# A change to a kernel

A Trainium2 kernel in Tile for eight cores. Each change is traced through the code before it is run; then its result is given, and at the end why.

## The inputs

From the reference program:

~~~python
D_MODEL = 1024
BATCH = 1
SEQ = 512
DEPTH = 2
HEAD_DIM = 64
MOBA_HEADS = D_MODEL // (2 * HEAD_DIM)
MOBA_BLOCK = 256
MOBA_TOPK = 3
NSA_HEADS = D_MODEL // (2 * HEAD_DIM)
NSA_KV_GROUPS = 2
NSA_HEADS_PER_GROUP = NSA_HEADS // NSA_KV_GROUPS
NSA_CMP_BLOCK = 32
NSA_CMP_STRIDE = 16
NSA_CMP_HIDDEN = 256
NSA_SLC_BLOCK = 64
NSA_TOPN = 16
NSA_WINDOW = 512
NSA_FORCE_SCORE = 1e6
FOX_HEADS = D_MODEL // HEAD_DIM
D_FF = 4 * D_MODEL
REL_BUCKETS = 32
REL_MAX_DISTANCE = 1024
QUERY_BLOCK = 128
SEQ_ALIGN = MOBA_BLOCK
RMS_EPS = 1e-5
NEG_INF = -1e30
MOBA_W = MOBA_HEADS * HEAD_DIM
NSA_W = NSA_HEADS * HEAD_DIM
NSA_KV_W = NSA_KV_GROUPS * HEAD_DIM
EVEN_SPLITS = (MOBA_W, MOBA_W, MOBA_W, NSA_W) + (NSA_KV_W,) * 6 + (3 * NSA_HEADS,)
EVEN_IN = sum(EVEN_SPLITS)
FOX_W = FOX_HEADS * HEAD_DIM
ODD_SPLITS = (FOX_W, FOX_W, FOX_W, FOX_HEADS)
ODD_IN = sum(ODD_SPLITS)
N_BIAS_HEADS = MOBA_HEADS + NSA_HEADS
kernel_name = 'moba_nsa_fox_hybrid_trunk'
def setup_float32(seed: int = 0) -> dict:
    key = jax.random.key(0)
    ks = jax.random.split(key, 20)
    f32 = jnp.float32
    def nrm(k, shape, scale):
        return jax.random.normal(k, shape, f32) * scale
    n_even = (DEPTH + 1) // 2
    n_odd = DEPTH // 2
    cmp_in = NSA_CMP_BLOCK * HEAD_DIM
    return {
        'x': nrm(ks[0], (BATCH, SEQ, D_MODEL), 1.0),
        'rel_bias': nrm(ks[1], (REL_BUCKETS, N_BIAS_HEADS), 0.5),
        'mix_norm': 1.0 + nrm(ks[2], (DEPTH, D_MODEL), 0.02),
        'mlp_norm': 1.0 + nrm(ks[3], (DEPTH, D_MODEL), 0.02),
        'even_w_in': nrm(ks[4], (n_even, D_MODEL, EVEN_IN), D_MODEL ** -0.5),
        'even_w_out': nrm(ks[5], (n_even, MOBA_W + NSA_W, D_MODEL), (MOBA_W + NSA_W) ** -0.5),
        'cmp_pos_k': nrm(ks[6], (n_even, NSA_CMP_BLOCK, HEAD_DIM), 0.2),
        'cmp_pos_v': nrm(ks[7], (n_even, NSA_CMP_BLOCK, HEAD_DIM), 0.2),
        'cmp_k_w1': nrm(ks[8], (n_even, cmp_in, NSA_CMP_HIDDEN), cmp_in ** -0.5),
        'cmp_k_w2': nrm(ks[9], (n_even, NSA_CMP_HIDDEN, HEAD_DIM), NSA_CMP_HIDDEN ** -0.5),
        'cmp_v_w1': nrm(ks[10], (n_even, cmp_in, NSA_CMP_HIDDEN), cmp_in ** -0.5),
        'cmp_v_w2': nrm(ks[11], (n_even, NSA_CMP_HIDDEN, HEAD_DIM), NSA_CMP_HIDDEN ** -0.5),
        'odd_w_in': nrm(ks[12], (n_odd, D_MODEL, ODD_IN), D_MODEL ** -0.5),
        'odd_b_forget': 3.0 + nrm(ks[13], (n_odd, FOX_HEADS), 0.5),
        'odd_w_out': nrm(ks[14], (n_odd, FOX_W, D_MODEL), FOX_W ** -0.5),
        'mlp_w1': nrm(ks[15], (DEPTH, D_MODEL, D_FF), D_MODEL ** -0.5),
        'mlp_w2': nrm(ks[16], (DEPTH, D_FF, D_MODEL), D_FF ** -0.5),
        'final_norm': 1.0 + nrm(ks[17], (D_MODEL,), 0.02),
    }
def setup_float32(seed=0):
    import zlib
    import numpy as np
    out = dict(_drawn_inputs(seed))
    spreads = {}
    factors = {'mix_norm': 5.896, 'cmp_pos_k': 8.0, 'final_norm': 2.875}
    for name, (base, spread) in spreads.items():
        noise = np.random.default_rng([zlib.crc32(name.encode()), seed]).standard_normal(out[name].shape)
        drawn = base * np.exp(spread * noise) if base else spread * noise
        out[name] = __import__('jax').numpy.asarray(drawn.astype(out[name].dtype))
    for name, factor in factors.items():
        out[name] = (out[name] * factor).astype(out[name].dtype)
    return out
def setup_inputs():
    return {k: jnp.asarray(v).astype(jnp.bfloat16) for k, v in setup_float32(0).items()}
~~~

## The kernel

This version passes the check below. Parts that the changes do not touch are left out, as marked.

~~~python
import math
import numpy as np
import ml_dtypes
import concourse.bass as bass
from concourse import mybir
BF = mybir.dt.bfloat16
I32 = mybir.dt.int32
F32 = mybir.dt.float32
ALU = mybir.AluOpType
AF = mybir.ActivationFunctionType
AX = mybir.AxisListType
G8 = [list(range(8))]
NEG = -1e30
EPS = 1e-5
ALL8 = ("core_a", "core_b", "hbm")
ORD = {mybir.EngineType.PE, mybir.EngineType.DVE, mybir.EngineType.Activation}
QUAD = ("core_b", "hbm")
def input_shard_spec():
    return {
        "even_w_out": (None, None, ALL8),
        "odd_w_out": (None, None, ALL8),
        "mlp_w1": (None, None, ALL8),
        "mlp_w2": (None, ALL8, None),
        "mlp_norm": (None, ALL8),
        "cmp_k_w1": (None, None, QUAD),
        "cmp_v_w1": (None, None, QUAD),
        "cmp_k_w2": (None, QUAD, None),
        "cmp_v_w2": (None, QUAD, None),
    }
def _bucket(d):
    if d < 16:
        return d
    b = 0
    while (d ** 8) >= (16 ** 8) * (2 ** (3 * (b + 1))):
        b += 1
    return min(16 + b, 31)
def kernel(tc, ins, outs):
    nc = tc.nc
    out = outs[0]
    v, s, te, gp, sy = nc.vector, nc.scalar, nc.tensor, nc.gpsimd, nc.sync
# ... lines 41 to 48 left out
    with cpool as cp, wpool as wp, w3pool as w3, ppool as pp, pspool as pS:
        T = lambda name, shape, dt=BF, tag=None: cp.tile(shape, dt, name=name, tag=tag or name)
        W = lambda tag, shape, dt=F32: (w3 if tag in ("nm", "P", "pts", "L", "rl") else wp).tile(shape, dt, name=tag, tag=tag)
        PS = lambda tag, shape, dt=F32: (pS if tag == "mm" else pp).tile(shape, dt, name=tag, tag=tag)
        def bcast_all(dst, src, pattern, kind="repeat", stream=None):
            with tc.collective(replica_groups=G8, shared_outs=[dst], sems=1, stream=stream) as cc:
                (recv,) = cc.sems
                inc = cc.remote_dma_broadcast_einops(dst, src, remote_sem=recv, **{kind: pattern})
                cc.wait_inc(recv, inc, acquire=[dst])
        eye = np.eye(128, dtype=np.float32)
        cm = np.where(np.arange(128)[None, :] > np.arange(128)[:, None], NEG, 0.0).astype(np.float32)
# ... lines 60 to 70 left out
        ident, anti, cmask = con[:, 0:128], con[:, 128:256], con[:, 256:384]
# ... lines 72 to 91 left out
        for dst, sec in ((wq[:, :, 0:64], 0), (wq[:, :, 64:128], 3), (wv[:, :, 0:64], 2)):
            sy.dma_start(out=dst, in_=winp[:, :, bass.ds(pid * 64 + 512 * sec, 64)])
        sy.dma_start(out=wv[:, :, 64:67], in_=winp[:, :, bass.ds(pid * 3 + 2816, 3)])
        fd = nc.dram_tensor("fd", [2, 1024], BF, kind="Internal")
# ... lines 96 to 99 left out
        def warm0(n):
            ps = PS("o", [128, 512])
            for _ in range(n):
                te.matmul(ps[:], wsrc[:, 0:128], wsrc[:], start=True, stop=True)
        warm0(7)
        with tc.manual_schedule(engines=ORD):
# ... lines 106 to 123 left out
            def rstd_of(r, ssq, n, recip=False):
                t0 = W("rst", [128, 4])
                v.tensor_scalar(t0[:, 0:n], ssq, 1.0 / 1024, EPS, ALU.mult, ALU.add)
                if recip:
                    v.reciprocal(r, t0[:, 0:n])
                else:
                    s.activation(t0[:, 0:n], t0[:, 0:n], AF.Ln)
                    s.activation(r, t0[:, 0:n], AF.Exp, scale=-0.5)
            def to_bc(cols, n):
                ps = PS("o", [128, 512])
                for i in range(n):
                    te.transpose(ps[:, i * 128:(i + 1) * 128], cols[:, i:i + 1].to_broadcast([128, 128]), identf[:])
                return ps[:, 0:n * 128]
            junk = T("junk", [128, 1024], tag="fin0")
            ssq = T("ssq", [128, 4], F32)
            def sqr(i):
                s.activation(junk[:], xt(i), AF.Square, accum_out=ssq[:, i:i + 1])
# ... lines 141 to 154 left out
            oh_lo = T("oh_lo", [128, 8, 128])
            def x_chunk(c, mid=None):
                pt = PS("pt" if c % 2 else "mm", [128, 512], BF)
                for i in range(4):
                    te.transpose(pt[:, i * 128:(i + 1) * 128], xt(i)[:, c * 128:(c + 1) * 128], ident)
                if c == 0:
                    v.tensor_scalar_mul(xh(c), pt[:], g0f[:, c:c + 1])
                else:
                    s.activation(xh(c), pt[:], AF.Copy, scale=g0f[:, c:c + 1])
                if mid is not None:
                    mid()
                v.scalar_tensor_tensor(xl(c), pt[:], g0f[:, c:c + 1], xh(c), ALU.mult, ALU.subtract)
            rst0 = T("rst0", [128, 4], F32)
            def rs_a():
                v.tensor_scalar(rst0[:], ssq[:], 1.0 / 1024, EPS, ALU.mult, ALU.add)
                s.activation(rst0[:], rst0[:], AF.Ln)
            def own_half(h_, lo):
                if lo:
                    v.tensor_copy(oh_lo[:, h_ * 4:h_ * 4 + 4], xls[h_][:, :, bass.ds(j4 * 128, 128)])
                else:
                    gp.tensor_copy(oh_hi[:, h_ * 4:h_ * 4 + 4], xhs[h_][:, :, bass.ds(j4 * 128, 128)])
# ... lines 176 to 193 left out
            kps = PS("mm", [128, 512])
            def k_mm(part, c, lo):
                te.matmul(kps[:], wk[:, c], part(c), start=(c == 0 and not lo), stop=(c == 7 and lo))
            own_ps = [PS("mm", [128, 512]) for _ in range(3)]
            def own_mm(gi, part, c, lo):
                l_, r_ = (w6[gi][:, c], part[:, c]) if gi < 2 else (part[:, c], w6[2][:, c])
                te.matmul(own_ps[gi][:, 0:128], l_, r_, start=(c == 0 and not lo), stop=(c == 7 and lo))
            def own_ev(gi):
                if gi < 2:
                    v.tensor_mul(kf[:, gi], own_ps[gi][:, 0:128], own(rs0_bc))
                else:
                    v.tensor_scalar_mul(kf[:, gi], own_ps[gi][:, 0:128], rso[:, 0:1])
# ... lines 206 to 271 left out
            def comp_kc():
                e0 = kve[0][:].rearrange("p r (a b) -> p r a b", a=2)
                for a in range(2):
                    gp.tensor_copy(kc2[:, a].rearrange("p (r b) -> p r b", r=4), e0[:, bass.ds(grp * 4, 4), a, :])
            def comp_kv(first):
                e1 = kve[1][:].rearrange("p r (a b) -> p r a b", a=4)
                def kcp(dst, off, a):
                    for h_ in range(2):
                        gp.tensor_copy(dst[h_ * 64:h_ * 64 + 64, a].rearrange("p (r b) -> p r b", r=4), e1[off:off + 64, bass.ds(grp * 4, 4), a * 2, :])
# ... lines 281 to 290 left out
            def comp_pos():
                ptp = PS("pt", [128, 512], BF)
                te.transpose(ptp[:, 0:32], pos_t[:], ident[0:32, 0:32])
                v.tensor_copy(posT[:], ptp[:, 0:32])
            def comp_const():
                cps = PS("o", [128, 512])
                for p in range(32):
                    te.matmul(cps[:, 0:1], w1c(p), posT[:, p:p + 1], start=(p == 0), stop=(p == 31))
                v.tensor_copy(cpos[:], cps[:, 0:1])
# ... lines 300 to 315 left out
            def comp_send():
                c2 = PS("o", [128, 512])
                te.matmul(c2[:, 0:31], w2k[:], hdh[:], start=True, stop=False, skip_group_check=True)
                te.matmul(c2[:, 0:31], w2k[:], hdl[:], start=False, stop=False, skip_group_check=True)
                te.matmul(c2[0:31, 32:96], hdh[:], w2v[:], start=False, stop=False, skip_group_check=True)
                te.matmul(c2[0:31, 32:96], hdl[:], w2v[:], start=False, stop=True, skip_group_check=True)
                s.copy(cs[:, 0:31], c2[:, 0:31])
                s.copy(cs[0:31, 32:96], c2[0:31, 32:96])
                bcast_all(ce[:], cs[:], "R p f -> S p R f")
            def comp_recv():
                csum = T("csum", [128, 96], F32)
                v.tensor_reduce(csum[:], ce[:, bass.ds(grp * 4, 4), :].rearrange("p r f -> p f r"), AX.X, ALU.add)
                v.tensor_copy(kch[:], csum[:, 0:32])
                v.tensor_tensor(kcl[:], csum[:, 0:32], kch[:], ALU.subtract)
                v.tensor_copy(vch[:], csum[0:32, 32:96])
                v.tensor_tensor(vcl[:], csum[0:32, 32:96], vch[:], ALU.subtract)
# ... lines 332 to 341 left out
            qps = PS("mm", [128, 512])
            def q_pass(part, lo):
                for c in range(8):
                    te.matmul(qps[:], wq[:, c], part(c), start=(c == 0 and not lo), stop=(c == 7 and lo))
# ... lines 346 to 355 left out
            def hold(tile_ap, src_ap, e=None):
                (e or gp).tensor_copy(tile_ap, src_ap)
            def load_mlp(l, held, part=None, e=None):
                w1_ = ins["mlp_w1"][l].rearrange("(c p) n -> p c n", p=128)
                if part == 1:
# ... lines 361 to 393 left out
            def v_tile(i):
                ps = PS("mm", [128, 512])
                n = 0
                for part in (xh, xl):
                    for c in range(8):
                        te.matmul(ps[:, 0:67], part(c)[:, i * 128:(i + 1) * 128], wv[:, c], start=(n == 0), stop=(n == 15))
                        n += 1
                return ps
            def v_ev(i, ps):
                s.activation(vmh[:, i], ps[:, 0:64], AF.Copy, scale=rs0[:, i:i + 1])
                v.scalar_tensor_tensor(vml[:, i], ps[:, 0:64], rs0[:, i:i + 1], vmh[:, i], ALU.mult, ALU.subtract)
                v.tensor_scalar(gz[:, i], ps[:, 64:67], rs0[:, i:i + 1], -80.0, ALU.mult, ALU.max)
# ... lines 406 to 418 left out
        def hold_m2():
            held1 = ce[0:1, 0, 0:1]
            load_mlp(0, held1, 1)
            prep1(held1)
        o0 = T("o0", [128, 4, 128], F32)
        cnt = [0]
        class Unit:
            def __init__(self, nk, pieces, vals, fin, gcol=None):
                self.nk, self.pieces, self.vals, self.fin, self.gcol = nk, pieces, vals, fin, gcol
                self.S = None
            def a1(self, n):
                self.S, self.done = PS("mm", [128, 512]), 0
                self.more(n)
            def more(self, n):
                nk, S, last = self.nk, self.S, len(self.pieces) - 1
                for k in range(self.done, n):
                    lt, (ra_, c0) = self.pieces[k]
                    te.matmul(S[:, 0:nk] if c0 is None else S[:, c0:nk], lt, ra_, start=(k == 0), stop=(k == last))
                self.done = n
            def a(self):
# ... lines 439 to 441 left out
                S = self.S
# ... lines 443 to 463 left out
            def g(self):
                if self.gcol is not None:
                    s.activation(self.rl[:], self.rl[:], AF.Copy, scale=self.gcol)
            def c(self):
                O = PS("o", [128, 512])
                kr = min(self.nk, 128)
                for n_, (k, va) in enumerate(self.vals):
                    te.matmul(O[:, 0:64], self.pts[0:kr, k * 128:(k + 1) * 128], va, start=(n_ == 0), stop=(n_ == len(self.vals) - 1))
                self.fin(O[:, 0:64], self.rl)
        pend = []
        def push(u, cp=None):
            if len(pend) >= 3:
                pend[-3].b(cp)
            u.a()
            if len(pend) >= 3:
                pend[-3].g()
            pend.append(u)
            if len(pend) >= 5:
                pend.pop(0).c()
        def flush():
            todo = [u for u in pend[-3:]]
            for u, cp in zip(todo, (s.copy, v.tensor_copy, v.tensor_copy)):
                u.b(cp)
                u.g()
                if len(pend) > 0:
                    pend.pop(0).c()
            while pend:
                pend.pop(0).c()
        def fin0(i, u):
            def fin(O, rl):
                if u == 0:
                    v.tensor_scalar_mul(o0[:, i, 0:64], O, rl[:])
                elif u == 1:
                    v.tensor_scalar(o0[:, i, 64:128], O, rl[:], gate[:, i, u:u + 1], ALU.mult, ALU.mult)
                else:
                    v.scalar_tensor_tensor(o0[:, i, 64:128], O, rl[:], o0[:, i, 64:128], ALU.mult, ALU.add)
            return fin
        def unit0(i, u):
            nk = (i + 1) * 128
            qs = slice(i * 128, nk)
            b0 = (3 - i) * 128
            if u == 3:
                return Unit(31, [(qn[:, qs], (kch[:, 0:31], None)), (qn[:, qs], (kcl[:, 0:31], None)),
                                 (anti, (strips[1][:, b0 + 31:b0 + 31 + 481:16], None))],
                            [(0, vch[0:31]), (0, vcl[0:31])], fin0(i, u), gate[:, i, 3:4])
            q2, kh, kl, st, vh, vl, vo = (
                (qm, kmh[:, 0:nk], kml[:, 0:nk], 0, vmh, vml, None),
                (qn, ks2[:, 0, 0:nk], ks2[:, 1, 0:nk], 1, vv2[:, 0], vv2[:, 1], 0),
                (qn, kw2[:, 0, 0:nk], kw2[:, 1, 0:nk], 1, vv2[:, 0], vv2[:, 1], 64))[u]
            vals = [(k, vp[:, k] if vo is None else vp[:, k * 128 + vo:k * 128 + vo + 64]) for k in range(i + 1) for vp in (vh, vl)]
            return Unit(nk, [(q2[:, qs], (kh, None)), (q2[:, qs], (kl, None)), (anti, (strips[st][:, b0:b0 + nk], None))],
                        vals, fin0(i, u), gate[:, i, 2:3] if u == 2 else None)
        h1 = T("h1", [128, 512], F32)
        gmf = T("gmf", [128, 2], F32)
        g1f = T("g1f", [128, 1], F32)
        def out0_a(hf):
            ohl = W("ohl", [128, 2, 2, 128], BF)
            v.tensor_copy(ohl[:, 0], o0[:, hf * 2:hf * 2 + 2])
            v.tensor_tensor(ohl[:, 1], o0[:, hf * 2:hf * 2 + 2], ohl[:, 0], ALU.subtract)
            return ohl
        def out0_t(ohl):
            osend = W("osend", [128, 2, 256], BF)
            pt = PS("pt", [128, 512], BF)
            for hl in range(2):
                for i in range(2):
                    te.transpose(pt[:, (hl * 2 + i) * 128:(hl * 2 + i + 1) * 128], ohl[:, hl, i], ident)
            v.tensor_copy(osend[:].rearrange("p a b -> p (a b)"), pt[:])
            return osend
        def out0_x(hf, osend):
            oe = T(f"oe{hf}", [128, 8, 512], tag=f"b8{hf}")
            bcast_all(oe[:], osend[:].rearrange("p a b -> p (a b)"), "R p f -> S p R f", stream=hf)
            return oe
        def out0_mm(hf, oe, ps, rr):
            for r in rr:
                for hl in range(2):
                    te.matmul(ps[:, 0:256], wo0[:, r], oe[:, r, hl * 256:(hl + 1) * 256], start=(r == 0 and hl == 0), stop=False, skip_group_check=True)
        def out0_end(hf, ps):
            for i in range(2):
                te.matmul(ps[:, i * 128:(i + 1) * 128], xres[:, hf * 2 + i], ident, start=False, stop=(i == 1), skip_group_check=True)
            hs = W("hs", [128, 256], BF)
            s.activation(hs[:], ps[:, 0:256], AF.Copy, scale=gmf[:, 0:1])
            sq = W("sq", [128, 256])
            s.activation(sq[:], ps[:, 0:256], AF.Square)
            v.tensor_copy(h1[:, hf * 256:hf * 256 + 256], ps[:, 0:256])
            return hs, sq
        def sq_of(hf, h):
            tk = slice(hf * 256, hf * 256 + 256)
            sq = W("sq", [128, 256])
            s.activation(sq[:], h[:, tk], AF.Square)
            return sq
        def sq_sums(hf, h):
            return sq_add(sq_of(hf, h))
        def sq_add(sq):
            sps = PS("o", [128, 512])
            for i in range(2):
                te.matmul(sps[:, i:i + 1], sq[:, i * 128:(i + 1) * 128], onesf[:, 0:1], start=True, stop=True)
            return sps
        def hs_of(hf, h, gcol):
            hs = W("hs", [128, 256], BF)
            v.tensor_scalar_mul(hs[:], h[:, hf * 256:hf * 256 + 256], gcol)
            return hs
        def send_h(tag, hf, h, gcol, with_sq, src=None):
            tk = slice(hf * 256, hf * 256 + 256)
            hs = W("hs", [128, 256], BF)
            if src is None:
                v.tensor_scalar_mul(hs[:], h[:, tk], gcol)
            else:
                s.activation(hs[:], src, AF.Copy, scale=gcol)
            return send_go(tag, hf, hs, sq_out(sq_sums(hf, h)))
        def sq_out(sps):
            sqs = W("sqs", [128, 2])
            v.tensor_copy(sqs[:], sps[:, 0:2])
            return sqs
        def send_go(tag, hf, hs, sqs):
            he = T(f"he{tag}{hf}", [128, 8, 256], tag=("hem" if tag[0] == "m" else "heb") + str(hf))
            sqe = T(f"sqe{tag}{hf}", [128, 8, 2], F32)
            with tc.collective(replica_groups=G8, shared_outs=[he[:], sqe[:]], sems=2, stream=hf) as cc:
                r0_, r1_ = cc.sems
                i0 = cc.remote_dma_broadcast_einops(he[:], hs[:], remote_sem=r0_, repeat="R p f -> S p R f")
                i1 = cc.remote_dma_broadcast_einops(sqe[:], sqs[:], remote_sem=r1_, repeat="R p f -> S p R f")
                cc.wait_inc(r0_, i0, acquire=[he[:]])
                cc.wait_inc(r1_, i1, acquire=[sqe[:]])
            return he, sqe
        def sq_tot(sqe):
            t = W("sst", [128, 2])
            v.tensor_reduce(t[:], sqe[:].rearrange("p r f -> p f r"), AX.X, ALU.add)
            return t
        def mlp_r2(hf, t):
            r2 = T(f"r2_{hf}", [128, 2], F32)
            rstd_of(r2[:], sq_tot(t)[:], 2, recip=True)
            r2bc = T(f"r2bc_{hf}", [128, 256], F32)
            s.copy(r2bc[:], to_bc(r2, 2))
            return r2, r2bc
        def mlp_up(l, hf, he, mps=(0, 1), a=None):
            if a is None:
                a = T(f"a{l}{hf}", [128, 4, 256], tag=f"a{hf}")
            for mp in mps:
                zp = PS("mm", [128, 512])
                for m in range(2):
                    for c in range(8):
                        te.matmul(zp[:, m * 256:(m + 1) * 256], m1(l, c)[:, (mp * 2 + m) * 128:(mp * 2 + m + 1) * 128], he[:, c],
                                  start=(m == 0 and c == 0), stop=(m == 1 and c == 7), skip_group_check=True)
                rz = W("rz", [128, 512], BF)
                s.activation(rz[:], zp[:], AF.Relu)
                v.tensor_mul(a[:, mp * 2:mp * 2 + 2].rearrange("p a b -> p (a b)"), rz[:], rz[:])
            return a
        def up_piece(l, he, a, mp, m, zp):
            for c in range(8):
                te.matmul(zp[:, m * 256:(m + 1) * 256], m1(l, c)[:, (mp * 2 + m) * 128:(mp * 2 + m + 1) * 128], he[:, c],
                          start=(m == 0 and c == 0), stop=(m == 1 and c == 7), skip_group_check=True)
        def up_act(a, mp, zp):
            rz = W("rz", [128, 512], BF)
            s.activation(rz[:], zp[:], AF.Relu)
            v.tensor_mul(a[:, mp * 2:mp * 2 + 2].rearrange("p a b -> p (a b)"), rz[:], rz[:])
        def mlp_down(l, hf, a):
            snd = T(f"snd{l}{hf}", [128, 8, 256], tag=f"snd{hf}")
            for mp in range(4):
                yp = PS("mm", [128, 512])
                for m in range(2):
                    for k in range(4):
                        te.matmul(yp[:, m * 256:(m + 1) * 256], m2[l][:, k, (mp * 2 + m) * 128:(mp * 2 + m + 1) * 128], a[:, k],
                                  start=(m == 0 and k == 0), stop=(m == 1 and k == 3), skip_group_check=True)
                dst = snd[:, mp * 2:mp * 2 + 2]
                src = yp[:].rearrange("p (a b) -> p a b", a=2)
                if mp % 2:
                    s.copy(dst, src)
                else:
                    v.tensor_copy(dst, src)
            rcv = T(f"rcv{l}{hf}", [128, 8, 256], tag=f"rcv{hf}")
            bcast_all(rcv[:], snd[:], "R p S f -> S p R f", kind="rearrange", stream=hf)
            return rcv
        def mlp_tail_down(l, a, tags):
            snds = [T(f"sndx{i}", [128, 8, 128], tag=tags[i]) for i in range(2)]
            for i in range(2):
                snd = snds[i]
                for mp in range(4):
                    yp = PS("mm", [128, 512])
                    for m in range(2):
                        for k in range(4):
                            te.matmul(yp[:, m * 128:(m + 1) * 128], m2[l][:, k, (mp * 2 + m) * 128:(mp * 2 + m + 1) * 128], a[:, k, i * 128:(i + 1) * 128],
                                      start=(m == 0 and k == 0), stop=(m == 1 and k == 3), skip_group_check=True)
                    dst = snd[:, mp * 2:mp * 2 + 2]
                    src = yp[:, 0:256].rearrange("p (a b) -> p a b", a=2)
                    (s.copy if mp % 2 else v.tensor_copy)(dst, src)
            rcvs = [T(f"rcvx{i}", [128, 8, 128], tag=tags[2 + i]) for i in range(2)]
            with tc.collective(replica_groups=G8, shared_outs=[rcvs[0][:], rcvs[1][:]], sems=2, stream="tail") as cc:
                incs = [cc.remote_dma_broadcast_einops(rcvs[i][:], snds[i][:], remote_sem=cc.sems[i], rearrange="R p S f -> S p R f") for i in range(2)]
                for i in range(2):
                    cc.wait_inc(cc.sems[i], incs[i], acquire=[rcvs[i][:]])
            return rcvs
        def tail_send(rcvs, r2, rx0):
            hss = []
            for i in range(2):
                rcv = rcvs[i]
                rp = PS("mm", [128, 512])
                for r in range(8):
                    te.matmul(rp[:, 0:128], rcv[:, r, 0:128], ident, start=(r == 0), stop=(r == 7))
                h4 = W("h4", [128, 256])
                hs = W("hsx", [128, 65], I32)
                sq = W("sq", [128, 256])
                v.scalar_tensor_tensor(h4[:, 0:128], rp[:, 0:128], r2[:, i:i + 1], h3t[:, 2 + i], ALU.mult, ALU.add)
                s.activation(sq[:, 0:128], h4[:, 0:128], AF.Square, accum_out=hs[:, 64:65].bitcast(F32))
                v.tensor_mul(hs[:, 0:64].bitcast(BF), h4[:, 0:128], gfin[:])
                hss.append(hs)
                if i == 0:
                    rs = W("rs1", [128, 2])
                    rstd_of(rs[:], sq_tot(rx0[1])[:], 2)
            hes = [T(f"hefx{i}", [128, 8, 65], I32, tag=f"hefx{i}") for i in range(2)]
            with tc.collective(replica_groups=G8, shared_outs=[hes[0][:], hes[1][:]], sems=2, stream="tail") as cc:
                incs = [cc.remote_dma_broadcast_einops(hes[i][:], hss[i][:], remote_sem=cc.sems[i], repeat="R p f -> S p R f") for i in range(2)]
                for i in range(2):
                    cc.wait_inc(cc.sems[i], incs[i], acquire=[hes[i][:]])
            for i in range(2):
                fin = T(f"fin_0{i}", [128, 1024], tag=f"fin{i}")
                v.tensor_scalar_mul(fin[:].rearrange("p (r f) -> p r f", r=8), rx0[0][:, :, i * 128:(i + 1) * 128], rs[:, i:i + 1])
                (sy, s)[i].dma_start(out=out[0, i * 128:i * 128 + 128, :], in_=fin[:])
            return hes
        def tail_rs(he):
            t = W("sst", [128, 2])
            v.tensor_reduce(t[:, 0:1], he[:, :, 64:65].bitcast(F32).rearrange("p r f -> p f r"), AX.X, ALU.add)
            rs = W("rs1", [128, 2])
            rstd_of(rs[:, 0:1], t[:, 0:1], 1)
            return rs
        def tail_final(i, he, rs):
            fin = T(f"finx{i}", [128, 1024], tag=("snd0", "snd1")[i])
            fv = fin[:].rearrange("p (r f) -> p r f", r=8)
            r0 = 256 + i * 128
            for q in range(2):
                v.tensor_scalar_mul(fv[:, q * 4:q * 4 + 4], he[:, q * 4:q * 4 + 4, 0:64].bitcast(BF), rs[:, 0:1])
                (sy, s)[q].dma_start(out=out[0, r0:r0 + 128, q * 512:(q + 1) * 512], in_=fin[:, q * 512:(q + 1) * 512])
        def mlp_sum(hf, rcv, r2bc, h, hnew):
            tk = slice(hf * 256, hf * 256 + 256)
            rp = PS("mm", [128, 512])
            for r in range(8):
                te.matmul(rp[:, 0:256], ident, rcv[:, r, 0:256], start=(r == 0), stop=(r == 7))
            v.tensor_mul(hnew[:, tk], rp[:, 0:256], r2bc[:])
            v.tensor_add(hnew[:, tk], hnew[:, tk], h[:, tk])
        v1 = T("v1", [128, 4, 128])
        fz = T("fz", [128, 4, 2], F32)
        bfg = T("bfg", [128, 2])
        lfh = T("lfh", [128, 4, 128])
        lfl = T("lfl", [128, 4, 128])
        o1 = T("o1", [128, 4, 128])
        qh1, kh1, cc1, ch1 = (T(n_, [128, 512]) for n_ in ("qh1", "kh1", "cc1", "ch1"))
        sel1 = T("sel1", [128, 2, 128])
        negm = T("negm", [128, 1], F32)
        def prep1(held):
            w1p = w1in.rearrange("(c p) n -> p c n", p=128)
            hold(wi1[0:1, 0, 0, 0:1], held)
            for sec in range(2):
                sy.dma_start(out=wi1[:, sec], in_=w1p[:, :, bass.ds(pid * 128 + sec * 1024, 128)])
            sy.dma_start(out=wvf[:, :, 0:128], in_=w1p[:, :, bass.ds(pid * 128 + 2048, 128)])
            sy.dma_start(out=wvf[:, :, 128:130], in_=w1p[:, :, bass.ds(pid * 2 + 3072, 2)])
            hold(wo1[0:1, 0, 0:1], held)
            sy.dma_start(out=bfg[:], in_=ins["odd_b_forget"][:, bass.ds(pid * 2, 2)].to_broadcast([128, 2]))
            sy.dma_start(out=wo1[:], in_=ins["odd_w_out"][0].rearrange("(c p) n -> p c n", p=128))
        def prep1b(held):
            load_mlp(1, held, e=v)
            hold(gfin[0:1, 0:1], held, v)
            sy.dma_start(out=gfin[:], in_=ins["final_norm"].rearrange("(o n) -> o n", o=1)[:, bass.ds(pid * 128, 128)].to_broadcast([128, 128]))
        def prep1_const():
            gp.memset(lfh[:], 0.0)
            gp.memset(lfl[:], 0.0)
            gp.memset(sel1[:], 0.0)
            gp.memset(negm[:], 0.0)
            for hh in range(2):
                r0 = hh * 64
                gp.memset(sel1[r0:r0 + 1, hh], -1.0)
                gp.memset(sel1[r0 + 32:r0 + 33, hh], -1.0)
                gp.memset(negm[r0 + 32:r0 + 33], -1.0)
        def vf_mm(hf, he, i, ps):
            for c in range(8):
                te.matmul(ps[:, i * 130:(i + 1) * 130], he[:, c, i * 128:(i + 1) * 128], wvf[:, c],
                          start=(i == 0 and c == 0), stop=(i == 1 and c == 7), skip_group_check=True)
        def vf_rs(hf, t):
            rs = W("rs1", [128, 2])
            rstd_of(rs[:], sq_tot(t)[:], 2)
            return rs
        def vf_bc(rs):
            rsb = W("rs1b", [128, 256])
            s.copy(rsb[:], to_bc(rs, 2))
            return rsb
        def vf_gate(hf, rs, ps):
            for i in range(2):
                v.scalar_tensor_tensor(fz[:, hf * 2 + i], ps[:, i * 130 + 128:i * 130 + 130], rs[:, i:i + 1], bfg[:], ALU.mult, ALU.add)
            fzh = fz[:, hf * 2:hf * 2 + 2]
            ax = W("ax", [128, 2, 2])
# ... lines 751 to 754 left out
            v.scalar_tensor_tensor(lfs[:], fzh, 0.0, ax[:], ALU.min, ALU.subtract)
            dup = lambda t_: t_[:].rearrange("p i (h d r) -> p i h d r", h=2, d=2)[:, hf * 2:hf * 2 + 2, :, :, 0]
            src = lfs[:].unsqueeze(3).to_broadcast([128, 2, 2, 2])
            v.tensor_copy(dup(lfh), src)
            v.tensor_tensor(dup(lfl), src, dup(lfh), ALU.subtract)
        def vf_v(hf, rs, ps):
            for i in range(2):
                s.activation(v1[:, hf * 2 + i], ps[:, i * 130:i * 130 + 128], AF.Copy, scale=rs[:, i:i + 1])
        def cum_pre(hf):
            cps = PS("o", [128, 512])
            for i in range(hf * 2):
                for n_, part in enumerate((lfh, lfl)):
                    te.matmul(cps[:, 0:256], part[:, i], tri[:, 128:384], start=(i == 0 and n_ == 0), stop=False, skip_group_check=True)
            return cps
        def cum_mm(hf, cps):
            for n_, part in enumerate((lfh, lfl)):
                te.matmul(cps[:, 0:256], part[:, hf * 2], tri[:, 0:256], start=(hf == 0 and n_ == 0), stop=False, skip_group_check=True)
            for n_, part in enumerate((lfh, lfl)):
                te.matmul(cps[:, 128:256], part[:, hf * 2 + 1], tri[:, 0:128], start=False, stop=(n_ == 1), skip_group_check=True)
        def cum_hi(hf, cps):
            s.copy(ch1[:, hf * 256:hf * 256 + 256], cps[:, 0:256])
        def cum_cc(hf, cps):
            tk = slice(hf * 256, hf * 256 + 256)
            v.scalar_tensor_tensor(cc1[:, tk], ch1[:, tk], negm[:], cps[:, 0:256], ALU.mult, ALU.add)
        def keep_warm(n, ps=None):
            if ps is None:
                ps = PS("o", [128, 512])
            for _ in range(n):
                te.matmul(ps[:], ident, kmh[:], start=True, stop=True)
        def qk_mm(hf, he, ps=None, sis=(0, 1)):
            if ps is None:
                ps = PS("mm", [128, 512])
            for si in sis:
                for c in range(8):
                    te.matmul(ps[:, si * 256:(si + 1) * 256], wi1[:, si, c], he[:, c],
                              start=(si == 0 and c == 0), stop=(si == 1 and c == 7), skip_group_check=True)
            return ps
        def qk_f(hf, ps, rsb):
            tk = slice(hf * 256, hf * 256 + 256)
            v.scalar_tensor_tensor(qh1[:, tk], ps[:, 0:256], 0.125, rsb[:], ALU.mult, ALU.mult)
            v.tensor_mul(kh1[:, tk], ps[:, 256:512], rsb[:])
        def fin1(i, hh):
            def fin(O, rl):
                v.tensor_scalar_mul(o1[:, i, hh * 64:hh * 64 + 64], O, rl[:])
            return fin
        def unit1(i, hh):
            nk = (i + 1) * 128
            qs = slice(i * 128, nk)
            me = slice(hh * 64, hh * 64 + 64)
            return Unit(nk, [(qh1[me, qs], (kh1[me, 0:nk], None)), (sel1[:, hh], (cc1[:, 0:nk], None)), (ident, (cmask, i * 128))],
                        [(k, v1[:, k, hh * 64:hh * 64 + 64]) for k in range(i + 1)], fin1(i, hh))
        def out1_a(hf):
            os1 = W("os1", [128, 256], BF)
            pt = PS("pt", [128, 512], BF)
            for i in range(2):
                te.transpose(pt[:, i * 128:(i + 1) * 128], o1[:, hf * 2 + i], ident)
            v.tensor_copy(os1[:], pt[:, 0:256])
            oe1 = T(f"oe1{hf}", [128, 8, 256], tag=f"oe1{hf}")
            bcast_all(oe1[:], os1[:], "R p f -> S p R f", stream=hf)
            return oe1
        def out1_b(hf, oe1, h2, h3):
            tk = slice(hf * 256, hf * 256 + 256)
            ps = PS("mm", [128, 512])
            for r in range(8):
                te.matmul(ps[:, 0:256], wo1[:, r], oe1[:, r], start=(r == 0), stop=(r == 7))
            v.tensor_add(h3[:, tk], ps[:, 0:256], h2[:, tk])
        h3t = T("h3t", [128, 4, 128], F32)
        def final_res(hf, h3):
            tps = PS("mm", [128, 512])
            for i in range(2):
                te.transpose(tps[:, i * 128:(i + 1) * 128], h3[:, hf * 256 + i * 128:hf * 256 + (i + 1) * 128], identf[:])
            s.copy(h3t[:, hf * 2:hf * 2 + 2].rearrange("p a b -> p (a b)"), tps[:, 0:256])
        def final_send(hf, rcv, r2):
            rp = PS("mm", [128, 512])
            for i in range(2):
                for r in range(8):
                    te.matmul(rp[:, i * 128:(i + 1) * 128], rcv[:, r, i * 128:(i + 1) * 128], ident, start=(i == 0 and r == 0), stop=(i == 1 and r == 7), skip_group_check=True)
            h4 = W("h4", [128, 256])
            hs = W("hs", [128, 256], BF)
            sqs = W("sqs", [128, 2])
            sq = W("sq", [128, 256])
            for i in range(2):
                ti = slice(i * 128, (i + 1) * 128)
                v.scalar_tensor_tensor(h4[:, ti], rp[:, ti], r2[:, i:i + 1], h3t[:, hf * 2 + i], ALU.mult, ALU.add)
                s.activation(sq[:, ti], h4[:, ti], AF.Square, accum_out=sqs[:, i:i + 1])
            v.tensor_tensor(hs[:].rearrange("p (i f) -> p i f", i=2), h4[:].rearrange("p (i f) -> p i f", i=2),
                            gfin[:].unsqueeze(1).to_broadcast([128, 2, 128]), ALU.mult)
            he = T(f"hef{hf}", [128, 8, 256], tag=f"heb{hf}")
            sqe = T(f"sqef{hf}", [128, 8, 2], F32)
            with tc.collective(replica_groups=G8, shared_outs=[he[:], sqe[:]], sems=2, stream=hf) as cc:
                r0_, r1_ = cc.sems
                i0 = cc.remote_dma_broadcast_einops(he[:], hs[:], remote_sem=r0_, repeat="R p f -> S p R f")
                i1 = cc.remote_dma_broadcast_einops(sqe[:], sqs[:], remote_sem=r1_, repeat="R p f -> S p R f")
                cc.wait_inc(r0_, i0, acquire=[he[:]])
                cc.wait_inc(r1_, i1, acquire=[sqe[:]])
            return he, sqe
        h2 = T("h2", [128, 512], F32)
        h3 = T("h3", [128, 512], F32)
        with tc.manual_schedule(engines=ORD):
            hold_m2()
# ... lines 855 to 858 left out
            push(unit0(0, 2))
            v.tensor_copy(gmf[:], gm[:])
            v.tensor_copy(g1f[:], g1[:])
            comp_recv()
            push(unit0(1, 1))
# ... lines 864 to 877 left out
            oh_1 = out0_a(1)
            ps = PS("mm", [128, 512])
            keep_warm(1, ps)
            out0_mm(0, oe_0, ps, range(4))
            oe_1 = out0_x(1, out0_t(oh_1))
            out0_mm(0, oe_0, ps, range(4, 8))
            hs, sq = out0_end(0, ps)
            ps = PS("mm", [128, 512])
            keep_warm(3, ps)
            he_0, t_0 = send_go("m0", 0, hs, sq_out(sq_add(sq)))
            keep_warm(2, ps)
            out0_mm(1, oe_1, ps, range(8))
            hs, sq = out0_end(1, ps)
            a_0 = T("a00", [128, 4, 256], tag="a0")
            zp = PS("mm", [128, 512])
            up_piece(0, he_0, a_0, 0, 0, zp)
            sqs = sq_out(sq_add(sq))
            he_1, t_1 = send_go("m0", 1, hs, sqs)
            prep1b(sqs[0:1, 0:1])
            up_piece(0, he_0, a_0, 0, 1, zp)
            up_act(a_0, 0, zp)
            zp = PS("mm", [128, 512])
            up_piece(0, he_0, a_0, 1, 0, zp)
            up_piece(0, he_0, a_0, 1, 1, zp)
            up_act(a_0, 1, zp)
        _, rb_0 = mlp_r2(0, t_0)
        rcv_0 = mlp_down(0, 0, a_0)
        a_1 = mlp_up(0, 1, he_1)
        _, rb_1 = mlp_r2(1, t_1)
        mlp_sum(0, rcv_0, rb_0, h1, h2)
        rx_0 = send_h("a", 0, h2, g1f[:, 0:1], True)
        rcv_1 = mlp_down(0, 1, a_1)
        with tc.manual_schedule(engines=ORD):
            he, t = rx_0
            ps = PS("mm", [128, 512])
            for i in range(2):
                vf_mm(0, he, i, ps)
            rs = vf_rs(0, t)
            vf_gate(0, rs, ps)
            rsb = vf_bc(rs)
            ps_ = qk_mm(0, he)
            cps = cum_pre(0)
            cum_mm(0, cps)
            vf_v(0, rs, ps)
            cum_hi(0, cps)
            qk_f(0, ps_, rsb)
            cum_cc(0, cps)
            mlp_sum(1, rcv_1, rb_1, h1, h2)
            hs = hs_of(1, h2, g1f[:, 0:1])
            sq = sq_of(1, h2)
            keep_warm(2)
            us = [unit1(i, hh) for i in range(2) for hh in range(2)]
            us[0].a()
            us[1].a()
            us[2].a()
            sps = sq_add(sq)
            sqs = sq_out(sps)
            us[3].a()
            he, t = send_go("a", 1, hs, sqs)
            cv = v.tensor_copy
            us[0].b(cv)
# ... lines 939 to 941 left out
            us[1].c()
            us[2].b(s.copy)
            us[3].b(cv)
            ps = PS("mm", [128, 512])
            keep_warm(2, ps)
            us[2].c()
            us[3].c()
            rs = vf_rs(1, t)
            vf_mm(1, he, 0, ps)
            oe_0 = out1_a(0)
            vf_mm(1, he, 1, ps)
            cps = cum_pre(1)
            vf_gate(1, rs, ps)
            ps_ = qk_mm(1, he, sis=(0,))
            rsb = vf_bc(rs)
            qk_mm(1, he, ps_, sis=(1,))
            vf_v(1, rs, ps)
            cum_mm(1, cps)
            cum_hi(1, cps)
            qk_f(1, ps_, rsb)
            cum_cc(1, cps)
            out1_b(0, oe_0, h2, h3)
            hs = hs_of(0, h3, gmf[:, 1:2])
            sq = sq_of(0, h3)
            us = [unit1(i, hh) for i in range(2, 4) for hh in range(2)]
            us[0].a()
            us[1].a()
            us[2].a()
            sps = sq_add(sq)
            sqs = sq_out(sps)
            us[3].a()
            he_0, t_0 = send_go("m1", 0, hs, sqs)
            zp = PS("mm", [128, 512])
            us[0].b(cv)
            us[1].b(cv)
            keep_warm(3, zp)
            us[0].c()
            us[1].c()
            us[2].b(cv)
            us[3].b(cv)
            keep_warm(2, zp)
            us[2].c()
            us[3].c()
            keep_warm(2, zp)
            oe_1 = out1_a(1)
            a_0 = T("a10", [128, 4, 256], tag="a0")
            up_piece(1, he_0, a_0, 0, 0, zp)
            up_piece(1, he_0, a_0, 0, 1, zp)
            up_act(a_0, 0, zp)
            zp = PS("mm", [128, 512])
            up_piece(1, he_0, a_0, 1, 0, zp)
            up_piece(1, he_0, a_0, 1, 1, zp)
            up_act(a_0, 1, zp)
        r2_0, _ = mlp_r2(0, t_0)
        final_res(0, h3)
        out1_b(1, oe_1, h2, h3)
        he_1, t_1 = send_h("m1", 1, h3, gmf[:, 1:2], True)
        rcv_0 = mlp_down(1, 0, a_0)
        final_res(1, h3)
        a_1 = mlp_up(1, 1, he_1)
        r2_1, _ = mlp_r2(1, t_1)
        rx_0 = final_send(0, rcv_0, r2_0)
        rcvs = mlp_tail_down(1, a_1, ("b80", "b81", "rcv1", "hem0"))
        with tc.manual_schedule(engines=ORD):
            rxs = tail_send(rcvs, r2_1, rx_0)
            rss = [tail_rs(rx) for rx in rxs]
            for i in range(2):
                tail_final(i, rxs[i], rss[i])
~~~

## The check

Each version is built for the chip and then run in the instruction-level simulator with its race detector on. The run must end, and the outputs must be finite and agree with the reference within bounds. A version can fail by a data race, a semaphore race, a deadlock, NaN or inf, wrong values, a read of memory that it has not written, or a refusal by the build. The simulator fills memory that was never written with NaN and refuses most reads of bytes that still belong to an earlier tile. Tile gives a tile its slot at its first write; tiles of one tag take their slots in the order in which the code first writes them, while other ready work may be reordered; a deadlock over slots is found when the kernel is built.

## Change 1, to the kernel above

~~~diff
--- before.py
+++ after.py
@@ -588,69 +588,84 @@
             t = W("sst", [128, 2])
             v.tensor_reduce(t[:], sqe[:].rearrange("p r f -> p f r"), AX.X, ALU.add)
             return t
-        def mlp_r2(hf, t):
+        def r2_col(hf, t):
             r2 = T(f"r2_{hf}", [128, 2], F32)
             rstd_of(r2[:], sq_tot(t)[:], 2, recip=True)
+            return r2
+        def r2_bc(hf, r2):
             r2bc = T(f"r2bc_{hf}", [128, 256], F32)
             s.copy(r2bc[:], to_bc(r2, 2))
-            return r2, r2bc
-        def mlp_up(l, hf, he, mps=(0, 1), a=None):
-            if a is None:
-                a = T(f"a{l}{hf}", [128, 4, 256], tag=f"a{hf}")
-            for mp in mps:
-                zp = PS("mm", [128, 512])
-                for m in range(2):
-                    for c in range(8):
-                        te.matmul(zp[:, m * 256:(m + 1) * 256], m1(l, c)[:, (mp * 2 + m) * 128:(mp * 2 + m + 1) * 128], he[:, c],
-                                  start=(m == 0 and c == 0), stop=(m == 1 and c == 7), skip_group_check=True)
-                rz = W("rz", [128, 512], BF)
-                s.activation(rz[:], zp[:], AF.Relu)
-                v.tensor_mul(a[:, mp * 2:mp * 2 + 2].rearrange("p a b -> p (a b)"), rz[:], rz[:])
-            return a
+            return r2bc
         def up_piece(l, he, a, mp, m, zp):
             for c in range(8):
                 te.matmul(zp[:, m * 256:(m + 1) * 256], m1(l, c)[:, (mp * 2 + m) * 128:(mp * 2 + m + 1) * 128], he[:, c],
                           start=(m == 0 and c == 0), stop=(m == 1 and c == 7), skip_group_check=True)
-        def up_act(a, mp, zp):
+        def up_act(a, mp, zp, sq_eng=None):
             rz = W("rz", [128, 512], BF)
             s.activation(rz[:], zp[:], AF.Relu)
-            v.tensor_mul(a[:, mp * 2:mp * 2 + 2].rearrange("p a b -> p (a b)"), rz[:], rz[:])
-        def mlp_down(l, hf, a):
+            dst = a[:, mp * 2:mp * 2 + 2].rearrange("p a b -> p (a b)")
+            if sq_eng is s:
+                s.activation(dst, rz[:], AF.Square)
+            else:
+                v.tensor_mul(dst, rz[:], rz[:])
+        def mlp_down(l, hf, a, mid=None):
             snd = T(f"snd{l}{hf}", [128, 8, 256], tag=f"snd{hf}")
-            for mp in range(4):
+            def mm(yp, c0, mp, m, k, st, sp):
+                te.matmul(yp[:, c0:c0 + 256], m2[l][:, k, (mp * 2 + m) * 128:(mp * 2 + m + 1) * 128], a[:, k], start=st, stop=sp, skip_group_check=True)
+            yps = [PS("mm", [128, 512]) for _ in range(2)]
+            for ks in ((0, 1), (2, 3)):
+                for mp in range(2):
+                    for m in range(2):
+                        for k in ks:
+                            mm(yps[mp], m * 256, mp, m, k, m == 0 and k == 0, m == 1 and k == 3)
+            two = lambda yp: yp[:].rearrange("p (a b) -> p a b", a=2)
+            v.tensor_copy(snd[:, 0:2], two(yps[0]))
+            s.copy(snd[:, 2:4], two(yps[1]))
+            if mid is not None:
+                mid()
+            yp = PS("mm", [128, 512])
+            for m in range(2):
+                for k in range(4):
+                    mm(yp, m * 256, 2, m, k, m == 0 and k == 0, m == 1 and k == 3)
+            v.tensor_copy(snd[:, 4:6], two(yp))
+            for m in range(2):
                 yp = PS("mm", [128, 512])
-                for m in range(2):
-                    for k in range(4):
-                        te.matmul(yp[:, m * 256:(m + 1) * 256], m2[l][:, k, (mp * 2 + m) * 128:(mp * 2 + m + 1) * 128], a[:, k],
-                                  start=(m == 0 and k == 0), stop=(m == 1 and k == 3), skip_group_check=True)
-                dst = snd[:, mp * 2:mp * 2 + 2]
-                src = yp[:].rearrange("p (a b) -> p a b", a=2)
-                if mp % 2:
-                    s.copy(dst, src)
-                else:
-                    v.tensor_copy(dst, src)
+                for k in range(4):
+                    mm(yp, 0, 3, m, k, k == 0, k == 3)
+                (s.copy if m else v.tensor_copy)(snd[:, 6 + m], yp[:, 0:256])
             rcv = T(f"rcv{l}{hf}", [128, 8, 256], tag=f"rcv{hf}")
             bcast_all(rcv[:], snd[:], "R p S f -> S p R f", kind="rearrange", stream=hf)
             return rcv
-        def mlp_tail_down(l, a, tags):
+        def rank_sum(rcv, dt):
+            y = W("ysum" + ("b" if dt is BF else ""), [128, 256], dt)
+            for i in range(2):
+                ti = slice(i * 128, (i + 1) * 128)
+                v.tensor_reduce(y[:, ti], rcv[:, :, ti].rearrange("p r f -> p f r"), AX.X, ALU.add)
+            return y
+        def mlp_tail_down(l, a, tags, mid):
             snds = [T(f"sndx{i}", [128, 8, 128], tag=tags[i]) for i in range(2)]
             for i in range(2):
                 snd = snds[i]
+                yps = [PS("mm", [128, 512]) for _ in range(4)]
+                def part(mp, ks):
+                    for m in range(2):
+                        for k in ks:
+                            te.matmul(yps[mp][:, m * 128:(m + 1) * 128], m2[l][:, k, (mp * 2 + m) * 128:(mp * 2 + m + 1) * 128], a[:, k, i * 128:(i + 1) * 128],
+                                      start=(m == 0 and k == 0), stop=(m == 1 and k == 3), skip_group_check=True)
+                if i == 0:
+                    for mp in range(4):
+                        part(mp, (0, 1))
                 for mp in range(4):
-                    yp = PS("mm", [128, 512])
-                    for m in range(2):
-                        for k in range(4):
-                            te.matmul(yp[:, m * 128:(m + 1) * 128], m2[l][:, k, (mp * 2 + m) * 128:(mp * 2 + m + 1) * 128], a[:, k, i * 128:(i + 1) * 128],
-                                      start=(m == 0 and k == 0), stop=(m == 1 and k == 3), skip_group_check=True)
-                    dst = snd[:, mp * 2:mp * 2 + 2]
-                    src = yp[:, 0:256].rearrange("p (a b) -> p a b", a=2)
-                    (s.copy if mp % 2 else v.tensor_copy)(dst, src)
+                    part(mp, range(2, 4) if i == 0 else range(4))
+                    (s.copy if mp % 2 else v.tensor_copy)(snd[:, mp * 2:mp * 2 + 2], yps[mp][:, 0:256].rearrange("p (a b) -> p a b", a=2))
+                if i == 0:
+                    rx = mid()
             rcvs = [T(f"rcvx{i}", [128, 8, 128], tag=tags[2 + i]) for i in range(2)]
             with tc.collective(replica_groups=G8, shared_outs=[rcvs[0][:], rcvs[1][:]], sems=2, stream="tail") as cc:
                 incs = [cc.remote_dma_broadcast_einops(rcvs[i][:], snds[i][:], remote_sem=cc.sems[i], rearrange="R p S f -> S p R f") for i in range(2)]
                 for i in range(2):
                     cc.wait_inc(cc.sems[i], incs[i], acquire=[rcvs[i][:]])
-            return rcvs
+            return rcvs, rx
         def tail_send(rcvs, r2, rx0):
             hss = []
             for i in range(2):
@@ -691,6 +706,11 @@
             for q in range(2):
                 v.tensor_scalar_mul(fv[:, q * 4:q * 4 + 4], he[:, q * 4:q * 4 + 4, 0:64].bitcast(BF), rs[:, 0:1])
                 (sy, s)[q].dma_start(out=out[0, r0:r0 + 128, q * 512:(q + 1) * 512], in_=fin[:, q * 512:(q + 1) * 512])
+        def mlp_sum_v(hf, rcv, r2bc, h, hnew):
+            tk = slice(hf * 256, hf * 256 + 256)
+            y = rank_sum(rcv, F32)
+            v.tensor_mul(hnew[:, tk], y[:], r2bc[:])
+            v.tensor_add(hnew[:, tk], hnew[:, tk], h[:, tk])
         def mlp_sum(hf, rcv, r2bc, h, hnew):
             tk = slice(hf * 256, hf * 256 + 256)
             rp = PS("mm", [128, 512])
@@ -824,11 +844,10 @@
             for i in range(2):
                 te.transpose(tps[:, i * 128:(i + 1) * 128], h3[:, hf * 256 + i * 128:hf * 256 + (i + 1) * 128], identf[:])
             s.copy(h3t[:, hf * 2:hf * 2 + 2].rearrange("p a b -> p (a b)"), tps[:, 0:256])
-        def final_send(hf, rcv, r2):
-            rp = PS("mm", [128, 512])
-            for i in range(2):
-                for r in range(8):
-                    te.matmul(rp[:, i * 128:(i + 1) * 128], rcv[:, r, i * 128:(i + 1) * 128], ident, start=(i == 0 and r == 0), stop=(i == 1 and r == 7), skip_group_check=True)
+        def final_send(hf, y, r2):
+            rp = PS("pt", [128, 512], BF)
+            for i in range(2):
+                te.transpose(rp[:, i * 128:(i + 1) * 128], y[:, i * 128:(i + 1) * 128], ident)
             h4 = W("h4", [128, 256])
             hs = W("hs", [128, 256], BF)
             sqs = W("sqs", [128, 2])
@@ -894,20 +913,34 @@
             sqs = sq_out(sq_add(sq))
             he_1, t_1 = send_go("m0", 1, hs, sqs)
             prep1b(sqs[0:1, 0:1])
+            r2_0 = r2_col(0, t_0)
             up_piece(0, he_0, a_0, 0, 1, zp)
             up_act(a_0, 0, zp)
             zp = PS("mm", [128, 512])
             up_piece(0, he_0, a_0, 1, 0, zp)
             up_piece(0, he_0, a_0, 1, 1, zp)
             up_act(a_0, 1, zp)
-        _, rb_0 = mlp_r2(0, t_0)
-        rcv_0 = mlp_down(0, 0, a_0)
-        a_1 = mlp_up(0, 1, he_1)
-        _, rb_1 = mlp_r2(1, t_1)
-        mlp_sum(0, rcv_0, rb_0, h1, h2)
-        rx_0 = send_h("a", 0, h2, g1f[:, 0:1], True)
-        rcv_1 = mlp_down(0, 1, a_1)
-        with tc.manual_schedule(engines=ORD):
+            rb_0 = r2_bc(0, r2_0)
+            rcv_0 = mlp_down(0, 0, a_0)
+            r2_1 = r2_col(1, t_1)
+            a_1 = T("a01", [128, 4, 256], tag="a1")
+            zp = PS("mm", [128, 512])
+            up_piece(0, he_1, a_1, 0, 0, zp)
+            up_piece(0, he_1, a_1, 0, 1, zp)
+            up_act(a_1, 0, zp)
+            zp = PS("mm", [128, 512])
+            up_piece(0, he_1, a_1, 1, 0, zp)
+            up_piece(0, he_1, a_1, 1, 1, zp)
+            up_act(a_1, 1, zp, s)
+            rb_1 = r2_bc(1, r2_1)
+            mlp_sum_v(0, rcv_0, rb_0, h1, h2)
+            hs = hs_of(0, h2, g1f[:, 0:1])
+            sq = sq_of(0, h2)
+            rx = []
+            def mid():
+                rx.append(send_go("a", 0, hs, sq_out(sq_add(sq))))
+            rcv_1 = mlp_down(0, 1, a_1, mid)
+            rx_0 = rx[0]
             he, t = rx_0
             ps = PS("mm", [128, 512])
             for i in range(2):
@@ -992,17 +1025,29 @@
             up_piece(1, he_0, a_0, 1, 0, zp)
             up_piece(1, he_0, a_0, 1, 1, zp)
             up_act(a_0, 1, zp)
-        r2_0, _ = mlp_r2(0, t_0)
-        final_res(0, h3)
-        out1_b(1, oe_1, h2, h3)
-        he_1, t_1 = send_h("m1", 1, h3, gmf[:, 1:2], True)
-        rcv_0 = mlp_down(1, 0, a_0)
-        final_res(1, h3)
-        a_1 = mlp_up(1, 1, he_1)
-        r2_1, _ = mlp_r2(1, t_1)
-        rx_0 = final_send(0, rcv_0, r2_0)
-        rcvs = mlp_tail_down(1, a_1, ("b80", "b81", "rcv1", "hem0"))
-        with tc.manual_schedule(engines=ORD):
+            r2_0 = r2_col(0, t_0)
+            out1_b(1, oe_1, h2, h3)
+            hs = hs_of(1, h3, gmf[:, 1:2])
+            sq = sq_of(1, h3)
+            rx = []
+            def mid():
+                rx.append(send_go("m1", 1, hs, sq_out(sq_add(sq))))
+            rcv_0 = mlp_down(1, 0, a_0, mid)
+            he_1, t_1 = rx[0]
+            final_res(0, h3)
+            final_res(1, h3)
+            r2_1 = r2_col(1, t_1)
+            a_1 = T("a11", [128, 4, 256], tag="a1")
+            zp = PS("mm", [128, 512])
+            up_piece(1, he_1, a_1, 0, 0, zp)
+            up_piece(1, he_1, a_1, 0, 1, zp)
+            up_act(a_1, 0, zp)
+            zp = PS("mm", [128, 512])
+            up_piece(1, he_1, a_1, 1, 0, zp)
+            up_piece(1, he_1, a_1, 1, 1, zp)
+            up_act(a_1, 1, zp, s)
+            y0 = rank_sum(rcv_0, BF)
+            rcvs, rx_0 = mlp_tail_down(1, a_1, ("b80", "b81", "rcv1", "hem0"), lambda: final_send(0, y0, r2_0))
             rxs = tail_send(rcvs, r2_1, rx_0)
             rss = [tail_rs(rx) for rx in rxs]
             for i in range(2):
~~~

### Trace

1. The hunks in order.
 - `mlp_r2` is split into `r2_col` and `r2_bc`, with tags `r2_{hf}` and `r2bc_{hf}`. `mlp_up` goes. `up_act` gains a ScalarE square.
 - `mlp_down` holds two "mm" banks at once, splits k into (0,1) and (2,3), takes a `mid` callback, and gives the last two row blocks a bank each.
 - `rank_sum` is new: a VectorE add reduction over eight ranks into "ysum" (F32) or "ysumb" (BF), [128, 256].
 - `mlp_tail_down` takes four "mm" tiles per i and a `mid`.
 - `mlp_sum_v` uses `rank_sum` in F32.
 - `final_send` takes a summed `y` and transposes it into a BF "pt" bank.
 - The main sequence puts both MLP stretches under `manual_schedule`.

2. `mlp_down` accumulation. For mp=0, ks=(0,1): m0k0 start=True, m0k1, m1k0, m1k1, all others without start. Then mp=1 does the same in its own bank. Then ks=(2,3) gives m0k2, m0k3, m1k2, m1k3 with stop. Does the m=1 half get its first product right? The Trainium skill's PSUM page says `first_mm` clears the written bits of the whole 2 KiB bank. So m1k0 overwrites columns 256..511 and later k add. The m=0 bits stay set on columns 0..255 because no second start comes. Closed.

3. The rest of `mlp_down`. mp=2 fills `snd[:, 4:6]`. For mp=3, m=0 and m=1 each use columns 0..255 of a new tile with start at k==0, stop at k==3, and go to `snd[:, 6]` and `snd[:, 7]`. The weight slice is (3*2+m)*128, that is 768 and 896. All eight S blocks are written before `bcast_all`.

4. Can `mid` block PE inside `mlp_down`? For layer 0, `sq` comes from `sq_of(0, h2)`, after `mlp_sum_v`, which waits for `rcv_0`. That send was issued by the earlier `mlp_down(0, 0, a_0)`. PE does the mp 0 and 1 products, then `sq_add`. VectorE copies `yps[0]`, then does `sq_out`. ScalarE does the square before `s.copy`. No engine waits for something behind itself. In layer 1, `sq_of(1, h3)` follows `out1_b(1, oe_1, ...)`, whose `oe_1` was sent before. Closed.

5. Closures. `mid` reads `hs`, `sq` and `rx` at the call, and the call is made before any of them is rebound. `rx[0]` is taken after `mlp_down` returns. `part` reads `yps` and `i` of the current iteration. `rx` in `mlp_tail_down` is bound at i=0 and returned. Nothing is stale.

6. Slots in `mlp_tail_down`. At i=0, four tiles get `part(mp, (0, 1))` before any is evacuated. With three "mm" slots PE would stop at mp=3 for ever. The pool sizes are in the left-out lines. `kps` and the three `own_ps` are four "mm" tiles taken together, and "mm" has a pool of its own beside "o" and "pt"; 4+2+2 makes the eight banks. Nothing printed shows fewer than four, so no deadlock can be asserted. At i=1 each mp waits for an evacuation of i=0 that stands earlier on VectorE and ScalarE.

7. Reused tags. `r2_0` of layer 1 takes the slot of layer 0, whose last reader is the transpose in `r2_bc(0, r2_0)`, earlier on PE. "a1", "snd1" and "rcv1" have their layer 0 readers earlier as well. `sndx` on "b80"/"b81" follows the `out0_mm` reads of `oe`. `rcvx1` on "hem0" follows `up_piece(1, he_0, ...)`.

8. `mlp_sum_v` arithmetic. `rcv[:, :, ti]` is [128, 8, 128], rearranged to p f r, with X the rank axis. The result is feature by token, as `ident` times `rcv` gave. The output "ysum" is F32, then multiplied by `r2bc` and added to `h`. Same sum.

9. `up_act(..., s)` squares a written BF `rz` with `AF.Square` into `a`. The ScalarE page lists square among the functions, and both sides lie in SBUF. Legal, with the values of `tensor_mul`.

10. `final_send`. Originally `rcv[:, r, ti]` was lhsT and `ident` rhs, giving tokens by features. The transposes of `y[:, ti]` give the same layout. `y` is BF and `rp` is BF, which fits the PSUM page: transposes write the input dtype uncast. The 128 elements are an even unit-step run on a 4-byte boundary. The `scalar_tensor_tensor` has one PSUM input, `rp`, and `h3t` was written by the earlier `final_res` calls. Rounding the sum once to BF is a small error, comparable to the BF partials already sent.

11. How does that BF `y` come about? `y0 = rank_sum(rcv_0, BF)` runs `v.tensor_reduce(y[:, ti], ..., AX.X, ALU.add)` with a bfloat16 output. Every other printed add reduction writes F32: `csum`, the "sst" tiles, and each `accum_out` (`ssq`, `sqs`, the F32 bitcast of `hs`). The summed values previously accumulated in fp32 PSUM. The VectorE page says compute is fp32 internally, so the chip would round only at the output. The check, however, names low-precision accumulation as something the builder tests, and an add reduction into bfloat16 is the form such a test looks at. No printed line grants an exception around `rank_sum`; the `with cpool as cp, ...` line lists only pools. Lines 41 to 48 are left out, so an exception there cannot be excluded. The Trainium skill does not say what the builder does.

12. Space. "ysum" is 1 KiB and "ysumb" 512 bytes per partition per slot; growth is small and the total cannot be formed.

13. Weighing. Order, slots as far as they show, accumulation groups, layouts and closures hold. The remaining fault stands at build time: the BF output of the add reduction in `rank_sum(rcv_0, BF)`, the only one of its kind. The four-bank hold in `mlp_tail_down` is a lesser risk. The forecast is a refusal by the build at that reduction, with real doubt because an exception might stand in a left-out line.

Verdict before the run: the build refuses it (chance of passing: 42 in 100).

### Result

The version was refused by the build.

~~~text
ValueError: Not accumulating in float32! This might be a precision bug. Fix or silence `with nc.allow_low_precision(reason=...):`
~~~

## Trying a fix

Trace step 11 already found this fault. "Not accumulating in float32!" is aimed at the `ALU.add` reduction in `rank_sum`, whose output `y` becomes bfloat16 under `rank_sum(rcv_0, BF)`. The repair tried here is to reduce into F32 and round in a separate copy.

~~~diff
--- before.py
+++ after.py
@@ -638,8 +638,12 @@
             return rcv
         def rank_sum(rcv, dt):
-            y = W("ysum" + ("b" if dt is BF else ""), [128, 256], dt)
+            y = W("ysum", [128, 256])
             for i in range(2):
                 ti = slice(i * 128, (i + 1) * 128)
                 v.tensor_reduce(y[:, ti], rcv[:, :, ti].rearrange("p r f -> p f r"), AX.X, ALU.add)
+            if dt is BF:
+                yb = W("ysumb", [128, 256], BF)
+                v.tensor_copy(yb[:], y[:])
+                return yb
             return y
         def mlp_tail_down(l, a, tags, mid):
~~~

Both uses of `rank_sum` now reduce into F32, as `csum` and the "sst" tiles do, and `final_send` still gets a BF operand for its BF transpose. The tags "ysum" and "ysumb" and their sizes exist already, so no space is added. The copy follows the reductions on VectorE. What remains is a fault the refusal hid: the four "mm" tiles, likely within the pool, or the bounds after one extra rounding. Chance of passing: 80 in 100.

The patched version passed the check.

The run confirms that summing into F32 and rounding to BF in a separate copy gets past the refusal and stays within the bounds; it was not run on a chip. The patch cures the fault for the check and keeps the change, at the price of one more VectorE copy before `final_send`. The sum is still rounded to BF once, as in change 1, where the reduction's own output did it. The "one extra rounding" is therefore extra only against the kernel before the change, and the patch adds none. No other printed add reduction needs mending. The forecast's "likely within the pool" was a guess at left-out lines.

## Why change 1 failed

The rule comes from the message: the builder refuses an add reduction whose output is not float32, unless the code asks for an exception. Before the change the sum over ranks was no such reduction: matmuls through `ident` summed the ranks into an fp32 PSUM tile.

The VectorE page of the Trainium skill gives fp32 internal compute. The objection is thus to the output type as the builder sees it, not to a sum shown to be wrong.

On a chip. The build refuses this version, so no program exists and nothing reaches a chip.

The trace in hindsight. The forecast was right, and step 11 decided it: a bfloat16 output of an add reduction, against F32 in every other printed one.

One sentence of step 11 is false: the check as printed does not name low-precision accumulation; it names only a refusal by the build. The printed ground for the forecast was therefore the bfloat16 output beside the F32 ones, and the rule itself became visible only in the message.

Step 6 left the number of "mm" slots to unprinted lines. The patched version still takes four `yps` tiles and was built without a deadlock, so that doubt is settled. Step 11 also left open whether an exception stood in the left-out lines; the refusal shows that none covered this reduction. The code read in steps 2 to 5 and 7 to 9 stands in the patched version, unchanged but for the lines of `rank_sum`, whose F32 use does the same as before, and the BF transpose of step 10 passed with it.

To carry over. When a sum over ranks moves from fp32 PSUM matmuls to a VectorE add reduction, check the output type: this builder refuses bfloat16 there unless an exception is asked for. Reduce into F32 and round in a separate copy.
